# A change to a kernel

A Trainium2 kernel in Tile. Each change is traced through the code before it is run; then its result is given, and at the end why.

## The inputs

From the reference program:

~~~python
D_MODEL = 1024
BATCH = 1
SEQ = 1024
DEPTH = 2
DEC_BATCH = 1
DEC_SEQ = 64
PAST_LEN = 256
CHUNK = 64
Q_BLOCK = 128
N_MEM = 256
MEM_HEADS = 4
MEM_HD = 64
MEM_W = MEM_HEADS * MEM_HD
MIX_W = D_MODEL - MEM_W
RET_HEADS = 6
RET_HD = MIX_W // RET_HEADS
RET_THETA = 10000.0
DIFF_HEADS = 6
DIFF_HD = MIX_W // (2 * DIFF_HEADS)
ROPE_THETA = 500000.0
ROT_DIM = DIFF_HD // 4
D_FF = -(-8 * D_MODEL // (3 * 256)) * 256
ALPHA = (2 * DEPTH) ** 0.25
BETA = (8 * DEPTH) ** -0.25
N_RET = (DEPTH + 1) // 2
N_DIFF = DEPTH // 2
LN_EPS = 1e-5
NEG_INF = -1e30
kernel_name = "chunk_causal_retention_diffattn_memory_encoder_step"
~~~

The reference program's inputs, by name, type and shape:

~~~text
x_prompt: float32 [1, 1024, 1024]
x_sample: float32 [1, 64, 1024]
mem_prompt: float32 [1, 256, 1024]
cache_ret_state: float32 [1, 1, 6, 128, 128]
cache_diff_k: float32 [1, 1, 256, 6, 128]
cache_diff_v: float32 [1, 1, 256, 6, 128]
cache_mem_k: float32 [2, 1, 256, 4, 64]
cache_mem_v: float32 [2, 1, 256, 4, 64]
ret_w_in: float32 [1, 1024, 3328]
ret_gn_g: float32 [1, 768]
diff_w_in: float32 [1, 1024, 2560]
diff_lambda_q1: float32 [1, 64]
diff_lambda_k1: float32 [1, 64]
diff_lambda_q2: float32 [1, 64]
diff_lambda_k2: float32 [1, 64]
diff_subln_g: float32 [1, 128]
w_mem_kv: float32 [2, 1024, 512]
w_o: float32 [2, 1024, 1024]
ln1_g: float32 [2, 1024]
ln1_b: float32 [2, 1024]
w_gate: float32 [2, 1024, 2816]
w_up: float32 [2, 1024, 2816]
w_down: float32 [2, 2816, 1024]
ln2_g: float32 [2, 1024]
ln2_b: float32 [2, 1024]
~~~

## The kernel

This version passes the check below. Parts that the changes do not touch are left out, as marked.

~~~python
import math
from collections import deque
import numpy as np
import concourse.bacc as _bacc
import concourse.bass as bass
import concourse.tile as tile
from concourse import mybir
from concourse.bass_utils import run_bass_kernel_spmd
from concourse.masks import make_identity
F32 = mybir.dt.float32
F32R = mybir.dt.float32r
AF = mybir.ActivationFunctionType
OP = mybir.AluOpType
AX = mybir.AxisListType
D = 1024
# ... lines 16 to 18 left out
KT = D // 128
NM = 256
MH = 4
# ... lines 22 to 24 left out
MIX = HEADS * HD
PAST = 256
CHUNK = 64
DFF = 2816
NFF = DFF // 128
DEPTH = 2
ALPHA = (2 * DEPTH) ** 0.25
EPS = 1e-5
LAM_INIT = 0.8 - 0.6 * math.exp(-0.3)
NEG = -1e30
SETS = ((0, 2, 1, 3, 8), (4, 6, 5, 7))
GROUPS = ((0, 288), (576, 256))
COLS = (32, 160, 320, 448, 576, 704, 832, 960, 0)
# ... lines 38 to 47 stand in the diff
RING_WORDS = 8192
RING_GATE_UP = 7168
SPARE = 6
EXTRA = 6
SPACING = 700
FIRST = 6
LOWLAG = 3000
LNLAG = 2
XTLAG = 1
def steps(text):
    out = []
    for w in text.split():
        op, _, n = w.partition(":")
        out.append((int(n), op))
    return out
STEP = {
    "m": steps("f:3 S:2 T:1 f:2 X:3 S1:2 V:3 f:1 O:4 V2:3 f:8 E:0 S2:2"),
    0: steps("f:3 T:1 S:2 f:1 S1:2 f:2 X:3 V:3 O:4 f:1 f:1 f:1 f:8 E:0 V2:3 S2:2"),
    1: steps("S:2 f:3 X:3 T:1 f:1 f:2 V:3 S1:2 f:1 f:8 E:0 O:4 V2:3 S2:2"),
}
STEP["w"] = STEP[1]
STEP["s"] = steps("S:2 f:3 X:3 f:1 f:2 V:3 S1:2 f:1 T:1 f:8 E:0 O:4 V2:3 S2:2")
RAWS = 2
NT4 = 12
NS2 = 10
def constants():
    f = np.float32
    pos = np.concatenate([np.arange(SEQ), PAST + np.arange(SAMP), np.zeros(64)]).astype(f)
    def angles(theta, rot):
        half = rot // 2
        inv = np.exp(f(-math.log(theta)) * np.arange(half, dtype=f) * f(2.0) / f(rot)).astype(f)
# ... lines 79 to 101 left out
class Weights:
    def __init__(self, kern):
        self.k = kern
        self.raws = []
        self.by_tag = {}
        self.units = []
        self.place = []
        self.slot = {}
        self.done_at = {}
        self.raw = {}
        self.raw_at = {}
        self.next_raw = 0
        self.next_split = 0
# ... lines 115 to 123 left out
        self.low_on_pool = set()
        self.before_split = {}
        self.released = set()
        self.dest = {}
        self.late = {}
        self.wait_xt = set()
    def add_raw(self, loads, tag="raw"):
        j = len(self.raws)
        if j < FIRST:
            tag = "raw" if j < RAWS else "first"
        same = self.by_tag.setdefault(tag, [])
        depth = SPARE if tag == "spare" else RAWS
        before = same[-depth] if tag != "first" and len(same) >= depth else None
# ... lines 137 to 142 stand in the diff
        self.raws.append([load, "own", None, -1, 0])
        self.late[j] = len(self.units)
        return j
    def add_unit(self, cols, raws, src, x=None, after_split=None, after_low=None):
        u = len(self.units)
        self.units.append((cols, raws, src, after_split, after_low))
        for j in raws:
            self.raws[j][3] = u
        if x is None:
            w = 2 * cols
            if self.ptr < RING_GATE_UP < self.ptr + w:
                self.ptr = RING_GATE_UP
# ... lines 155 to 158 left out
            self.place.append(("ring", self.ptr, sorted(before - {-1})))
            self.ptr += w
        else:
            before = {self.x_owner[x]}
            self.x_owner[x] = u
            self.place.append(("extra", x, sorted(before - {-1})))
        return u
    def add(self, loads, cols=512, extra=None, tag="raw"):
        j = self.add_raw(loads, tag)
        return [self.add_unit(cols, [j], lambda e=e: self.raw[j][:, e, :cols], extra[e] if extra else None)
                for e in range(2)][0]
    def emit_raw(self):
        j = self.next_raw
        k = self.k
        loads, tag, _, _, spot = self.raws[j]
        if tag == "own":
            raw = None
            loads()
            loads = []
        elif tag == "spare":
            raw = k.spare(spot)
        elif tag == "raw":
            raw = k.rawp.tile([128, 2, 512], F32, name=f"raw{j}", tag="raw", bufs=RAWS)
        else:
            raw = k.t4([128, 2, 512], name="raw")
        for view, src in loads:
            k.nc.sync.dma_start(view(raw), src)
        self.raw[j] = raw
        self.raw_at[j] = k.pe
        self.next_raw += 1
    def raw_ok(self):
        j = self.next_raw
        if j < FIRST:
# ... lines 192 to 201 stand in the diff
        kind, at, before = self.place[u]
        if kind == "extra" and not self.x_ready:
            return False
        if u in self.wait_xt and not self.k.xt_free:
            return False
        return all(v in self.done_at and self.k.pe - self.done_at[v] >= lag for v in before)
    def storage(self, u):
        kind, at, _ = self.place[u]
        cols = self.units[u][0]
        k = self.k
        if kind == "ring" and at >= RING_GATE_UP:
            return k.ring_end[:, at - RING_GATE_UP:at - RING_GATE_UP + 2 * cols].rearrange("p (a n) -> p a n", a=2)
        if kind == "ring":
            return k.ring[:, at:at + 2 * cols].rearrange("p (a n) -> p a n", a=2)
        if at < 4:
            if at // 2 not in self.x_tiles:
                self.x_tiles[at // 2] = k.h9([128, 2, 2, 512], F32R, "wx")
            return self.x_tiles[at // 2][:, at % 2]
        if at not in self.x_tiles:
            self.x_tiles[at] = k.t4([128, 2, 512], F32R, "wx")
        return self.x_tiles[at]
    def need(self, raws, u):
# ... lines 224 to 229 stand in the diff
            if self.next_raw <= max(raws):
                self.emit_raw()
    def prepare(self, u):
        f = self.before_split.pop(u, None)
        if f:
            self.need(self.units[u][1], u)
            f()
    def emit_split(self):
        u = self.next_split
        k = self.k
        cols, raws, src, after_split, _ = self.units[u]
        self.need(raws, u)
# ... lines 242 to 245 left out
        self.slot[u] = s
        self.next_split += 1
        self.high_at.append(k.pe)
# ... lines 249 to 251 left out
        if u + 1 in self.before_split and (k.xt_free or u + 1 not in self.wait_xt):
            self.prepare(u + 1)
    def emit_low(self):
        u = self.next_low
        s = self.slot[u]
        cols, raws, src, _, after_low = self.units[u]
        e = self.k.nc.gpsimd if cols == 384 or u in self.low_on_pool else self.k.nc.vector
        v = src()
        e.tensor_tensor(s[:, 1], v, s[:, 0].bitcast(F32), op=OP.subtract)
# ... lines 261 to 265 left out
    def pump(self):
# ... lines 267 to 269 left out
        if self.next_low < self.next_split and k.pe - self.high_at[self.next_low] >= LOWLAG:
            self.emit_low()
        u = self.next_split
        if u >= len(self.place) or k.pe - self.last < SPACING:
# ... lines 274 to 276 left out
        j = max(self.units[u][1])
        if j not in self.raw or k.pe - self.raw_at[j] < 3500:
            return
        self.emit_split()
    def get(self, u):
        while self.next_split <= u:
            assert self.free(self.next_split, 0), (u, self.next_split)
            self.emit_split()
        while self.next_low <= u:
            self.emit_low()
        return self.slot[u]
# ... lines 288 to 290 left out
class Kern:
    def __init__(self, tc, ins, outs):
# ... lines 293 to 298 left out
        self.xt_free = False
        self.W = Weights(self)
        self.pending = deque()
    def mm(self, out, l, r, start, stop, n, fp32=False, chain=False):
        self.nc.tensor.matmul(out, l, r, start=start, stop=stop, skip_group_check=chain)
# ... lines 304 to 308 left out
    def s2(self, shape, dt=F32, name="s2"):
        self.cnt = getattr(self, "cnt", 0) + 1
        return self.s2p.tile(shape, dt, name=f"{name}_{self.cnt}", tag="s2", bufs=NS2)
    def t4(self, shape, dt=F32, name="t4"):
        self.cnt = getattr(self, "cnt", 0) + 1
        return self.t4p.tile(shape, dt, name=f"{name}_{self.cnt}", tag="t4", bufs=NT4)
# ... lines 315 to 317 left out
    def sm(self, shape, tag, bufs, dt=F32):
        self.cnt = getattr(self, "cnt", 0) + 1
        return self.smp.tile(shape, dt, name=f"{tag}_{self.cnt}", tag=tag, bufs=bufs)
    def ps(self, shape, tag="A"):
        self.cnt = getattr(self, "cnt", 0) + 1
        return self.psp.tile(shape, F32, name=f"ps{tag}_{self.cnt}", tag=tag, bufs=2)
    def split_h(self, h, src):
        self.nc.scalar.activation(h, src, AF.Copy)
    def split_l(self, l, src, h):
        self.nc.vector.tensor_tensor(l, src, h.bitcast(F32), op=OP.subtract)
# ... lines 328 to 333 left out
    def rows(self, k, part, c, n):
        return self.xt[k // 4][:, k % 4, part, c:c + n]
    def plan_weights(self):
        W = self.W
# ... lines 338 to 340 left out
        def u2(u, a, b):
            return lambda raw: raw[:, u, a:b]
        self.u_kv, self.u_mq, self.u_head, self.u_wo = {}, {}, {}, {}
        self.u_p, self.u_d = {}, {}
        def kv(l):
            src = i["w_mem_kv"][l]
            for k in range(0, KT, 2):
                b = W.add([(lambda raw: raw, src[k * 128:(k + 2) * 128, :].rearrange("(u p) n -> p u n", p=128))])
                for e in range(2):
                    self.u_kv[l, k + e] = (b + e, 0)
        def layer(l):
# ... lines 352 to 354 left out
            for k in range(0, KT, 4):
                b = W.add([(lambda raw: raw.rearrange("p u (e n) -> p (u e) n", e=2),
# ... lines 357 to 359 left out
            for h in range(HEADS):
                for k in range(0, KT, 2):
# ... lines 362 to 364 left out
                    for e in range(2):
                        src = win[(k + e) * 128:(k + e + 1) * 128, :blocks * MIX]
                        src = src.rearrange("p (b n) -> p b n", b=blocks)[:, :, h * 128:(h + 1) * 128]
                        loads.append((lambda raw, e=e: raw[:, e, :blocks * 128].rearrange("p (b n) -> p b n", b=blocks), src))
                    b = W.add(loads, blocks * 128, extra)
# ... lines 370 to 373 left out
            for g in range(len(SETS)):
                for half in range(2):
                    for k in range(0, KT, 2):
                        b = W.add([(lambda raw: raw,
                                    wo[k * 128:(k + 2) * 128, half * 512:(half + 1) * 512].rearrange("(u p) n -> p u n", p=128))])
                        for e in range(2):
                            self.u_wo[l, g, half, k + e] = (b + e, 0)
# ... lines 381 to 389 left out
    def plan_gate_up(self, l):
        W = self.W
        raws, sums = {}, {}
        def raw(name, ff, tag):
            src = self.i[name][l][:, ff * 128:(ff + 1) * 128].rearrange("(k p) n -> p k n", p=128)
            return W.add_raw([(lambda raw: raw.rearrange("p u (k n) -> p (u k) n", k=4), src)], tag)
        def part(ff, which, half):
            return W.raw[raws[ff][which]][:, half, :]
        def combine(ff):
            tt = self.nc.gpsimd.tensor_tensor
            s1, s2 = (self.s2([128, 512], name="sum") for _ in range(2))
            sums[ff] = s1, s2
            tt(s1, part(ff, 1, 0), part(ff, 1, 1), op=OP.add)
            tt(s2, s1, part(ff, 0, 0), op=OP.subtract)
            tt(part(ff, 1, 0), part(ff, 0, 0), part(ff, 1, 0), op=OP.subtract)
        def combine4(ff):
            self.nc.gpsimd.tensor_tensor(sums[ff][1], part(ff, 0, 1), sums[ff][1], op=OP.subtract)
        def first(ff):
            raws[ff] = raw("w_gate", ff, "raw"), raw("w_up", ff, "t4")
            g, u = raws[ff]
            self.u_p[l, ff, 1] = W.add_unit(512, [g, u], lambda: part(ff, 0, 0), after_split=lambda: combine(ff))
        def last(ff):
            g, u = raws[ff]
            self.u_p[l, ff, 3] = W.add_unit(512, [g], lambda: sums[ff][1])
            self.u_p[l, ff, 4] = W.add_unit(512, [u], lambda: part(ff, 1, 1))
        for ff in range(NFF + 1):
            if ff == 1:
                last(0)
            if ff < NFF:
                first(ff)
            if ff > 1:
                last(ff - 1)
            if ff < NFF:
                g, u = raws[ff]
                self.u_p[l, ff, 2] = W.add_unit(512, [g], lambda ff=ff: part(ff, 0, 1))
                self.u_p[l, ff, 6] = W.add_unit(512, [u], lambda ff=ff: sums[ff][1], after_low=lambda ff=ff: combine4(ff))
                self.u_p[l, ff, 7] = W.add_unit(512, [u], lambda ff=ff: part(ff, 1, 0))
# ... lines 427 to 433 stand in the diff
        return self.room[j // 3][:, at:at + 2, :]
    def plan_down(self, l):
        W = self.W
        w = self.i["w_down"][l]
        tt = self.nc.gpsimd.tensor_tensor
        def block(f, odd, half):
# ... lines 440 to 452 stand in the diff
                W.before_split[u] = before
            if p in (3, 2):
                W.low_on_pool.add(u)
# ... lines 456 to 508 stand in the diff
        n = self.ncol(t)
        if halves:
            pts = [self.ps([128, 4, 128], tag) for tag in ("pj", "A")]
        else:
            pt = self.ps([128, KT, 128], "S")
            pts = [pt[:, 0:4], pt[:, 4:8]]
        for k in range(KT):
            self.tr(pts[k // 4][:, k % 4, :n], src[:n, k * 128:(k + 1) * 128], self.ident[:n, :n])
        return pts if halves else pt
    def to_xt(self, t, src, halves=False):
        n = self.ncol(t)
        pt = self.transposed(t, src, halves)
        if t == 8:
            self.XS = self.t4([128, KT, 128], F32R, "XS")
        for e in range(2) if halves else (None,):
            self.put_xt(t, pt[:, :, :n] if e is None else pt[e][:, :, :n], e)
    def put_xt(self, t, pt, half=None):
        n = self.ncol(t)
        if t == 8:
            ks = slice(0, KT) if half is None else slice(4 * half, 4 * half + 4)
# ... lines 529 to 535 left out
        for e in range(2) if half is None else (half,):
            src = pt if half is not None else pt[:, 4 * e:4 * e + 4]
# ... lines 538 to 540 left out
    def own_tiles(self, g):
        if g == 0:
            big = {p: self.h9([128, 2, 4, 288], F32R, f"T{p}") for p in (6, 7)}
            low = [self.t4([128, 3, 288], F32R, "T4") for _ in range(2)]
            last = self.t4([128, 2, 288], F32R, "T4k")
            return big, low, last
        return {p: [self.t4([128, 4, 256], F32R, f"T{p}") for _ in range(2)] for p in (6, 7, 4)}
    def own(self, p, g, part, k, cs):
        t = self.T[g]
        if g == 1:
            return t[p][part][:, k, cs]
        big, low, last = t
        if p != 4:
            return big[p][:, part, k, cs]
        return last[:, part, cs] if k == 3 else low[part][:, k, cs]
    def moving(self, p, g, part, k):
        c, n = GROUPS[g]
        if p in (6, 7, 4):
            return self.own(p, g, part, k, slice(0, n))
        rows, second = {1: (k, 0), 2: (4 + k, 0), 3: (4 + k, 1), 5: (k, 1)}[p]
        return self.rows(rows, part, c + second * n, n)
    def pair(self, ta, tb, X):
# ... lines 563 to 572 left out
        cs = slice(at, at + n)
        y12, y22, t1, t2, t4 = (self.s2([128, 512], name="opd")[:, :4 * n].rearrange("p (k n) -> p k n", k=4)
# ... lines 575 to 577 left out
        nc.vector.tensor_tensor(t1, y12, pa[:, 0:4], op=OP.subtract)
        nc.vector.tensor_tensor(t2, y22, t1, op=OP.subtract)
# ... lines 580 to 583 left out
        nc.vector.tensor_tensor(t4, pa[:, 4:8], t2, op=OP.subtract)
        nc.vector.tensor_tensor(y12, y22, y12, op=OP.subtract)
# ... lines 586 to 591 left out
        for src, p in ((t2, 6), (y12, 7), (t4, 4)):
            for ks in (slice(0, 4),) if p != 4 or g else (slice(0, 3), 3):
                h, l = (self.own(p, g, e, ks, cs) for e in range(2))
                self.split_h(h, src[:, ks])
                self.split_l(l, src[:, ks], h)
    def proj(self, t, n, unit, out, mark):
        c = col(t)
        def piece(k):
            u, off = unit(k)
            s = self.W.get(u)
# ... lines 602 to 611 left out
            if mark and (k == KT - 1 or unit(k + 1)[0] != u):
                self.W.done(u)
        return [lambda k=k: piece(k) for k in range(KT)]
    def merge_sample(self, pj, n):
        tmp = self.s2([64, n], name="mrg")
        self.nc.scalar.activation(tmp, pj[0:64, :n], AF.Copy)
        self.nc.vector.tensor_tensor(tmp, pj[64:128, :n], tmp, op=OP.add)
# ... lines 619 to 623 left out
    def ln_stats(self, t, X):
        nc = self.nc
        n = self.ncol(t)
# ... lines 627 to 631 left out
        nc.vector.tensor_scalar(mv[:n, 2:3], mv[:n, 1:2], EPS, None, op0=OP.add)
        return mv, self.rstd(mv[:n, 2:3], n)
    def ln_apply(self, t, X, g, b, stats, parts=1):
        nc = self.nc
        n = self.ncol(t)
        mv, r = stats
        w = D // parts
        for e in range(parts):
            cs = slice(e * w, (e + 1) * w)
            nc.vector.scalar_tensor_tensor(X[:n, cs], X[:n, cs], mv[:n, 0:1], g[:n, cs], op0=OP.subtract, op1=OP.mult)
            nc.vector.scalar_tensor_tensor(X[:n, cs], X[:n, cs], r[:n], b[:n, cs], op0=OP.mult, op1=OP.add)
    def ln_next(self, q, t, X, g, b, after, parts=1, last=None, lag=1):
        q.append((t, self.ln_stats(t, X[t])))
        while len(q) > (0 if t == last else lag):
            u, st = q.popleft()
            self.ln_apply(u, X[u], g, b, st, parts)
            after(u)
    def load_row(self, src):
        t = self.t4([128, D], name="gb")
        self.nc.sync.dma_start(t, bcast_rows(src, D))
        return t
    def stack_keys(self, ks, pt):
        self.split_h(ks, pt)
        self.nc.vector.tensor_tensor(ks[64:128], pt[64:128], ks[64:128].bitcast(F32), op=OP.subtract)
# ... lines 656 to 659 left out
    def mem_keys(self, ks, kt, dup):
        pt = self.ps([128, MH, 128])
# ... lines 662 to 664 left out
    def mem_cache(self, l):
        nc = self.nc
        ks = self.t4([128, MH, NM], F32R, "KSs")
# ... lines 668 to 670 left out
        for kt in range(2):
# ... lines 672 to 675 left out
            dups.append(d)
# ... lines 677 to 680 left out
    def mem_item(self, l, t, keys, HT):
        nc = self.nc
        n = self.ncol(t)
        s = {}
        def start():
            s["pj"] = self.ps([128, 512], "pj")
            return self.proj(t, 256, lambda k: self.u_mq[l, k], s["pj"][:, :256], t == 8)
        def E():
            src = s["pj"][:, :256] if t < 8 else self.merge_sample(s["pj"], 256)
            s["dup"] = self.s2([128, 512], name="qdup")
            self.dup(s["dup"], src, n, MH)
        def T():
            pt = self.ps([128, MH, 128])
# ... lines 694 to 699 left out
        def S():
            ks = keys[t == 8][0]
            sp = self.ps([128, MH, NM], "S")
            for hd in range(MH):
                self.mm(sp[:n, hd], s["qh"][:, hd, :n], ks[:, hd], True, False, NM)
                self.mm(sp[:n, hd], s["ql"][:, hd, :n], ks[:, hd], False, True, NM)
            s["sp"] = sp
        def S1():
            sp = s["sp"]
            mx = self.sm([128, MH, 3], "mx", 3)
            nc.vector.reduce_max(mx[:n, :, 0], sp[:n], axis=AX.X)
            nc.vector.tensor_scalar(mx[:n, :, 0], mx[:n, :, 0], -0.125, None, op0=OP.mult)
            e = s["e"] = self.h9([128, MH, NM], name="me")
            for hd in range(MH):
                nc.scalar.activation(e[:n, hd], sp[:n, hd], AF.Exp, bias=mx[:n, hd, 0:1], scale=0.125,
# ... lines 715 to 721 left out
        def X():
            pt = self.ps([128, 2, MH, 128], "S")
# ... lines 724 to 729 left out
        def V():
            v = keys[t == 8][1]
            op = self.ps([128, MH, 128])
# ... lines 733 to 739 left out
        return {"start": start, "E": E, "T": T, "S": S, "S1": S1, "S2": S2, "X": X, "V": V}
# ... lines 741 to 746 left out
    def ret_item(self, h, t, hs, HT):
        nc = self.nc
        n = self.ncol(t)
        s = {}
        def start():
# ... lines 752 to 758 left out
            s["pj"] = self.ps([128, 512], "pj")
            return self.proj(t, 512, lambda k: self.u_head[0, h, k], s["pj"], t == 8)
        def E():
# ... lines 762 to 766 left out
            tt = self.s2([128, 512], name="rtt")
# ... lines 768 to 771 left out
            t4 = tt[:n, 256:512].rearrange("p (a b c) -> p a b c", a=2, b=2)
# ... lines 773 to 790 left out
        def S():
            w = s["w"]
            sp = self.ps([128, 128])
            self.mm(sp[:n, :n], w[:, 128:128 + n], w[:, 0:n], True, True, n, fp32=True)
            nc.vector.tensor_tensor(w[:n, 384:384 + n], sp[:n, :n], hs["dm"][:n, :n], op=OP.mult)
        def V():
# ... lines 797 to 848 left out
    def diff_item(self, h, t, hs, HT):
# ... lines 850 to 858 left out
            s["pj"] = self.ps([128, 512], "pj")
# ... lines 860 to 895 left out
        def S():
# ... lines 897 to 902 left out
            for j, (ks, m) in enumerate(chunks):
                sp = self.ps([128, 2, 512], "S")
# ... lines 905 to 946 left out
                pt = self.ps([128, 4, 128], "pj" if q0 else "A")
# ... lines 948 to 956 left out
        def V():
# ... lines 958 to 979 left out
    def mixer(self, l, keys, hooks):
# ... lines 981 to 989 left out
        X = {}
# ... lines 991 to 994 left out
        def get(i, st):
            if 0 <= i < M:
                f = items[i][2].get(st)
                if f:
                    f()
                if st == "O" and items[i][0] == HEADS - 1:
                    self.split_ht(items[i][1], HT)
        for i in range(M):
# ... lines 1003 to 1008 left out
            if kind == "m":
                if t < 8:
                    HT[t] = self.t4([128, KT, 128], name=f"HT{t}")
                else:
                    HT[t] = self.ht8p.tile([128, KT, 64], F32, name=f"HT8_{l}", tag="ht8", bufs=1)
            q = deque(it["start"]())
            def fill(m):
                for _ in range(m):
                    if q:
                        q.popleft()()
            fill(1 if t == 0 else 0)
            late = l == 1 and i > 9 and items[i - 1][1] == 8 and items[i - 1][0] != "w"
            for lag, op in STEP["m" if kind == "m" else "s" if late else "w" if kind == "w" else l]:
                if op == "f":
                    fill(lag)
                else:
                    get(i - lag, op)
                    if op == "O":
                        while self.pending:
                            self.pending.popleft()()
            fill(8)
        return X
    def split_ht(self, t, HT):
        if t == 8:
            self.XS = self.t4([128, KT, 128], F32R, "XS")
        self.put_xt(t, HT[t])
    def x_src(self, l, t):
        n = self.ncol(t)
        if l:
            return self.spill[l, t]
        return self.i["x_prompt"][0, t * 128:(t + 1) * 128, :] if t < 8 else self.i["x_sample"][0]
    def wo_item(self, l, g, t, half, X):
        nc = self.nc
        n = self.ncol(t)
        cs = slice(half * 512, (half + 1) * 512)
        s = {}
        def start():
            if half == 0:
                X[t] = self.t4([128, D], name=f"X{t}")
                nc.sync.dma_start(X[t][:n], self.x_src(l, t))
            s["pj"] = self.ps([128, 512], "pj")
            return self.proj(t, 512, lambda k: self.u_wo[l, g, half, k], s["pj"], t == SETS[g][-1])
        def E():
            pj = s["pj"]
            nc.vector.scalar_tensor_tensor(X[t][:n, cs], X[t][:n, cs], ALPHA, pj[:n], op0=OP.mult, op1=OP.add)
            if t == 8:
                nc.vector.tensor_tensor(X[t][:n, cs], pj[64:128], X[t][:n, cs], op=OP.add)
        return {"start": start, "E": E}
    def wo(self, l, X):
        nc = self.nc
        q = deque()
        g, b = self.load_row(self.i["ln1_g"][l]), self.load_row(self.i["ln1_b"][l])
        self.T = {}
        todo = deque()
        passes = [(0, 1), (1, 0), (1, 1)]
        def after(u):
            nc.gpsimd.dma_start(self.mid[l, u], X[u][:self.ncol(u)])
            if u == 8 or u in (2, 3, 6, 7):
                todo.append((step, lambda: self.pair(8 if u == 8 else u - 2, u, X)))
        step = 0
        for st, half in passes:
            for t in SETS[st]:
                it = self.wo_item(l, st, t, half, X)
# ... lines 1072 to 1074 left out
                if half:
                    self.ln_next(q, t, X, g, b, after, last=SETS[1][-1])
                elif q:
                    u, stt = q.popleft()
                    self.ln_apply(u, X[u], g, b, stt)
                    after(u)
                if todo and todo[0][0] < step:
                    todo.popleft()[1]()
                step += 1
        self.t4_raws = True
        self.pending.extend(f for _, f in todo)
    def gate_up(self, l):
        nc = self.nc
        W = self.W
        tags = ["pj", "A"]
# ... lines 1090 to 1093 left out
        def bank():
            st["i"] += 1
            return self.ps([128, 512], tags[st["i"] % 2])
        def product(ff, p, g, start, last):
            n = w[g]
            u = self.u_p[l, ff, p]
            sl = W.get(u)
            out = s[ff, {1: "c1", 6: "c1", 5: "c1", 3: "c1", 2: "c2", 7: "c3", 4: "c3"}[p], g][:, :n]
            for k in range(4):
                wh, wl = sl[:, 0, k * 128:(k + 1) * 128], sl[:, 1, k * 128:(k + 1) * 128]
                xh, xl = self.moving(p, g, 0, k), self.moving(p, g, 1, k)
                self.mm(out, wh, xh, start and k == 0, False, n, chain=True)
                self.mm(out, wh, xl, False, False, n, chain=True)
                self.mm(out, wl, xh, False, k == 3, n, chain=True)
            if last:
                W.done(u)
# ... lines 1110 to 1113 left out
        def P1(ff, g, last=True):
            s[ff, "c1", g] = bank()
            product(ff, 1, g, True, last)
            nc.scalar.activation(tile(ff, "s1", g), s[ff, "c1", g][:, :w[g]], AF.Copy)
        def P2(ff, g, last=True):
            s[ff, "c2", g] = bank()
            product(ff, 2, g, True, last)
            a = tile(ff, "s1", g)
            nc.vector.tensor_tensor(a, s[ff, "c2", g][:, :w[g]], a, op=OP.add)
            nc.scalar.activation(a, a, AF.Silu)
        def P6(ff, g, last=True):
            product(ff, 6, g, False, last)
            nc.scalar.activation(tile(ff, "s2", g), s[ff, "c1", g][:, :w[g]], AF.Copy)
        def P7(ff, g, last=True):
            if ff == 0:
                s[ff, "c3", g] = bank()
            else:
                if (ff, "S") not in s:
                    s[ff, "S"] = self.ps([128, 2, 512], "S")
                s[ff, "c3", g] = s[ff, "S"][:, g]
            product(ff, 7, g, True, last)
        def P5(ff, g, last=True):
            product(ff, 5, g, False, last)
            a = tile(ff, "s4", g)
            nc.scalar.activation(a, s[ff, "c1", g][:, :w[g]], AF.Copy)
            nc.vector.tensor_tensor(a, s[ff, "c3", g][:, :w[g]], a, op=OP.add)
        def P3(ff, g, last=True):
            product(ff, 3, g, False, last)
# ... lines 1142 to 1144 left out
        def P4(ff, g, last=True):
            product(ff, 4, g, False, last)
            a, b = tile(ff, "s1", g), tile(ff, "s2", g)
            nc.vector.tensor_tensor(b, s[ff, "c3", g][:, :w[g]], b, op=OP.add)
# ... lines 1149 to 1151 left out
        later = deque()
        def store(dst, src):
            later.append([6, dst, src])
        def flush(all=False):
            for x in later:
                x[0] -= 1
            while later and (all or later[0][0] <= 0):
                _, dst, src = later.popleft()
                (nc.gpsimd if dst.dtype == F32R else nc.sync).dma_start(dst, src)
        def stage(i):
            return self.ring_end[:, 512 * i:512 * (i + 1)]
        def operands(ff):
            f, odd = ff // 2, ff % 2
            a, b = s[ff, "s1"], s[ff, "s4"]
            hs = self.sm([128, 128], "hn", 3, F32R)
            for e, x in enumerate((a, b)):
# ... lines 1168 to 1170 left out
            store(self.hs[l, odd, f // 4][:, f % 4, :], hs)
            tt = nc.gpsimd.tensor_tensor
            if not odd:
                store(self.ho[l, 1, f], a)
                tt(stage(0), a, b, op=OP.subtract)
# ... lines 1176 to 1178 left out
            tt(stage(1), b0, b, op=OP.add)
            tt(b0, stage(1), a0, op=OP.subtract)
            tt(a0, a, b0, op=OP.subtract)
            for p, x in ((6, b0), (5, stage(1)), (4, b), (3, a0), (2, a)):
                store(self.ho[l, p, f], x)
        def drain(m=0):
            while len(self.pending) > m:
                self.pending.popleft()()
# ... lines 1187 to 1195 left out
        for ff in range(1, NFF + 1):
# ... lines 1197 to 1201 left out
            for P, f in both:
                if f == 0 and ff == 1:
                    P(0, 1)
                elif f < NFF:
                    for g in range(2):
                        P(f, g, g == 1)
                        flush()
        flush(True)
    def down_start(self, l):
# ... lines 1211 to 1214 left out
        self.load_sample(l, 0, 0)
    def load_h(self, l, i):
        p, f = ORDER[i // NF], i % NF
        raw = self.hraw[i] = self.s2([128, 512], name="hr")
        self.nc.sync.dma_start(raw, self.ho[l, p, f])
    def load_sample(self, l, odd, part):
        x = self.hsam[odd, part] = self.s2([128, 4, 128], F32R, "hs")
        n = min(4, NF - 4 * part)
        self.nc.gpsimd.dma_start(x[:, :n], self.hs[l, odd, part][:, :n])
    def split_op(self, i):
        raw = self.hraw.pop(i)
        if i < 2:
            x = self.t4([128, 2, 512], F32R, "hT")
# ... lines 1228 to 1233 left out
        self.split_h(x[:, 0], raw)
        self.split_l(x[:, 1], raw, x[:, 0])
    def down(self, l):
        nc = self.nc
        W = self.W
        self.new_end(F32R)
        self.xt = None
        self.cnt += 1
        self.room = [self.xtp.tile([128, NF + SPARE, 512], F32, name=f"room{e}_{self.cnt}", tag="xt", bufs=2) for e in range(2)]
        self.xt_free = True
        self.hslots = [self.h9([128, 2, 2, 512], F32R, "hT") for _ in range(2)]
        X = {}
# ... lines 1246 to 1254 stand in the diff
            x = X[t][:, half * 512:(half + 1) * 512]
            if first:
                nc.vector.scalar_tensor_tensor(x, x, ALPHA, ps, op0=OP.mult, op1=OP.add)
            else:
                nc.vector.tensor_tensor(x, ps, x, op=OP.add)
        def take_sample(half, ps, first):
            x = X[8][:64, half * 512:(half + 1) * 512]
            if first:
                nc.vector.scalar_tensor_tensor(x, x, ALPHA, ps[0:64], op0=OP.mult, op1=OP.add)
            else:
                nc.vector.tensor_tensor(x, ps[0:64], x, op=OP.add)
            nc.vector.tensor_tensor(x, ps[64:128], x, op=OP.add)
# ... lines 1267 to 1277 stand in the diff
            s = W.get(self.u_d[l, p, f])
            wh, wl = s[:, 0], s[:, 1]
            h = self.hop[ORDER.index(p) * NF + f]
            c = slice(128 * pair, 128 * pair + 128)
            self.mm(out, h[:, 0, c], wh, start, False, 512, chain=True)
            self.mm(out, h[:, 0, c], wl, False, False, 512, chain=True)
            self.mm(out, h[:, 1, c], wh, False, stop, 512, chain=True)
        def sample(f, odd, unit, out):
            s = W.get(unit)
            x = self.hsam[odd, f // 4][:, f % 4, :]
            self.mm(out, x, s[:, 0], f == 0, False, 512)
            self.mm(out, x, s[:, 1], False, f == NF - 1, 512)
        done = {"load": 2, "split": 0}
        def ahead(i, loads, splits):
            while done["split"] < min(7 * NF, i + splits):
                k = done["split"]
                if done["load"] <= k:
                    self.load_h(l, done["load"])
                    done["load"] += 1
                self.split_op(k)
                done["split"] += 1
            while done["load"] < min(7 * NF, i + loads):
                self.load_h(l, done["load"])
                done["load"] += 1
# ... lines 1302 to 1314 stand in the diff
            if kind == "S":
                out = [self.ps([128, 2, 512], "S") for _ in range(2)]
                return [out[0][:, 0], out[0][:, 1], out[1][:, 0], out[1][:, 1]]
            return [self.ps([128, 512], t) for t in ("pj", "pj", "A", "A")]
        V = None
        ahead(0, 3, 2)
# ... lines 1321 to 1331 stand in the diff
            whole = NF if p != 2 else NF - TAIL
            for f in range(whole):
# ... lines 1334 to 1341 stand in the diff
                        ahead(i, 6, 3)
                    elif pair == 3 and self.pending and p in (3, 2):
                        self.pending.popleft()()
                if sam:
                    sample(f, odd, self.u_d[l, unit, f], sp)
                    if f == NF - 1:
                        take_sample(half, sp, first)
                    if unit != p:
                        W.done(self.u_d[l, unit, f])
                W.done(self.u_d[l, p, f])
        ahead(7 * NF, 7 * NF, 7 * NF)
        for f in range(whole, NF):
            sample(f, odd, self.u_d[l, unit, f], sp)
        take_sample(half, sp, first)
        norm(8)
        for pair in range(4):
            for f in range(whole, NF):
                product(2, f, pair, dps[pair], False, f == NF - 1)
                if pair == 3:
# ... lines 1361 to 1368 stand in the diff
        i = self.i
        const = self.constp
        self.ident = const.tile([128, 128], F32, name="ident")
        mem = []
        for a in range(2):
            m = self.t4([128, D], name="mem")
            nc.sync.dma_start(m, i["mem_prompt"][0, a * 128:(a + 1) * 128, :])
            mem.append(m)
        self.plan_weights()
        make_identity(nc, self.ident)
        for _ in range(FIRST):
            self.W.emit_raw()
        xs = {}
        def load_x(t):
            xs[t] = self.t4([128, D], name=f"x{t}")
            nc.sync.dma_start(xs[t][:self.ncol(t)], self.x_src(0, t))
# ... lines 1385 to 1394 left out
        self.spill = {(1, t): self.drp.tile([self.ncol(t), D], F32, name=f"spill{t}") for t in range(9)}
        self.mid = {(l, t): self.drp.tile([self.ncol(t), D], F32, name=f"mid{l}_{t}") for l in range(DEPTH) for t in range(9)}
        self.ho = {(l, p, f): self.drp.tile([128, 512], F32, name=f"ho{l}_{p}_{f}")
                   for l in range(DEPTH) for p in ORDER for f in range(NF)}
        self.hs = {(l, odd, j): self.drp.tile([128, 4, 128], F32R, name=f"hs{l}_{odd}_{j}")
                   for l in range(DEPTH) for odd in range(2) for j in range(3)}
        mT = [self.h9([128, 4, 2, NM], F32R, "mT") for _ in range(2)]
        for a in range(2):
            pt = self.ps([128, KT, 128], "S")
# ... lines 1404 to 1412 left out
        for l in range(2):
            ks = self.t4([128, MH, NM], F32R, "KSm")
            v = self.s2([128, 2, 256], name="Vm")
            pjs = [self.ps([128, 512], "pj") for _ in range(2)]
            for k in range(KT):
                u, _ = self.u_kv[l, k]
                s = self.W.get(u)
# ... lines 1420 to 1426 left out
                if l == 0 and k % 2 == 1:
                    load_x(k // 2)
            for a in range(2):
# ... lines 1430 to 1432 left out
                rows = slice(a * 128, (a + 1) * 128)
# ... lines 1434 to 1436 left out
            if l == 0:
                keys0 = (ks, v)
                for t in range(4):
                    self.to_xt(t, xs[t])
                    load_x(t + 4)
                load_x(8)
# ... lines 1443 to 1450 left out
        for j, nm in enumerate(("diff_lambda_q1", "diff_lambda_k1", "diff_lambda_q2", "diff_lambda_k2")):
# ... lines 1452 to 1458 left out
        nc.vector.tensor_tensor(self.nlam, ld[:, 1:2], ld[:, 0:1], op=OP.subtract)
        nc.vector.tensor_scalar(self.nlam, self.nlam, -LAM_INIT, None, op0=OP.add)
        for l in range(DEPTH):
            if l == 0:
                kp = keys0
            else:
                ks = self.t4([128, MH, NM], F32R, "KSm")
# ... lines 1466 to 1475 left out
            hooks[3].append(cache)
            hooks[5].append(lambda keys=keys: keys["fin"]())
            for j, f in enumerate(list(self.pending)):
                hooks[1 + j].append(f)
            self.pending.clear()
            X = self.mixer(l, keys, hooks)
# ... lines 1482 to 1485 left out
def build(shapes, out_shapes):
    nc = _bacc.Bacc("TRN2", target_bir_lowering=False, num_devices=1)
    ins = {k: nc.dram_tensor(f"in_{k}_dram", s, F32, kind="ExternalInput").ap() for k, s in shapes.items()}
    outs = [nc.dram_tensor(f"out_{j}_dram", s, F32, kind="ExternalOutput").ap() for j, s in enumerate(out_shapes)]
    with tile.TileContext(nc) as tc:
        kern = Kern(tc, ins, outs)
        with tc.tile_pool(name="const", bufs=1) as kern.constp, \
                tc.tile_pool(name="xt", bufs=1) as kern.xtp, \
                tc.tile_pool(name="ring", bufs=1) as kern.ringp, \
                tc.tile_pool(name="raw", bufs=RAWS) as kern.rawp, \
                tc.tile_pool(name="t4", bufs=NT4) as kern.t4p, \
                tc.tile_pool(name="h9", bufs=2) as kern.h9p, \
                tc.tile_pool(name="ht8", bufs=1) as kern.ht8p, \
                tc.tile_pool(name="s2", bufs=NS2) as kern.s2p, \
                tc.tile_pool(name="sm", bufs=2) as kern.smp, \
                tc.tile_pool(name="ps", bufs=2, space=bass.MemoryType.PSUM) as kern.psp, \
# ... lines 1502 to 1505 left out
def kernel(**inputs):
    arrays = {k: np.asarray(v) for k, v in inputs.items()}
    arrays.update(constants())
    out_shapes = [(1, SEQ, D), (1, SAMP, D), (1, 1, HEADS, HD, HD), (1, 1, HEADS, HD, HD),
# ... lines 1510 to 1514 left out
~~~

## The check

Each version is built for the chip and then run in the instruction-level simulator with its race detector on. The run must end, and the outputs must be finite and agree with the reference within bounds. A version can fail by a data race, a semaphore race, a deadlock, NaN or inf, wrong values, a read of memory that it has not written, or a refusal by the build. The simulator fills memory that was never written with NaN and refuses most reads of bytes that still belong to an earlier tile. Tile gives a tile its slot at its first write; tiles of one tag take their slots in the order in which the code first writes them, while other ready work may be reordered; a deadlock over slots is found when the kernel is built.

## Change 1, to the kernel above

~~~diff
--- before.py
+++ after.py
@@ -38,10 +38,10 @@
 PAIRS = ((0, 2), (1, 3), (4, 6), (5, 7))
 FIRSTS = tuple(a for a, _ in PAIRS)
 SECONDS = tuple(b for _, b in PAIRS)
-ORDER = (1, 7, 6, 5, 4, 3, 2)
+ORDER = (1, 5, 6, 7, 4, 3, 2)
 NF = NFF // 2
-TAKES = {7: ((1, 0, True), (1, 1, True)), 1: ((0, 0, True),), 6: ((1, 0, False),),
-         5: ((0, 1, True), (1, 1, False)), 4: ((1, 0, False),), 3: ((0, 1, False),), 2: ((0, 0, False),)}
+TAKES = {1: ((0, 0, True),), 5: ((0, 1, True), (1, 1, True)), 6: ((0, 1, False), (1, 1, False), (1, 0, True)),
+         7: ((1, 1, False),), 4: ((1, 0, False),), 3: ((0, 1, False),), 2: ((0, 0, False),)}
 TAIL = 5
 def col(t):
     return COLS[t]
@@ -137,6 +137,7 @@
         spot = len(same) % depth
         same.append(j)
         self.raws.append([loads, tag, before, -1, spot])
+        self.late[j] = len(self.units)
         return j
     def add_into(self, load):
         j = len(self.raws)
@@ -192,10 +193,12 @@
             return True
         if j >= len(self.raws) or (self.raws[j][1] == "t4" and not self.k.t4_raws):
             return False
-        if self.raws[j][1] == "spare" and not self.k.xt_free:
+        if self.raws[j][1] == "spare" and not (self.k.xt_free and self.next_split >= self.late[j] - 8):
             return False
         if self.raws[j][1] == "own":
-            return self.k.xt_free and self.next_split >= self.late[j] - 4
+            return self.k.xt_free and self.next_split >= self.late[j] - 8
+        return self.spare_free(j)
+    def spare_free(self, j):
         before = self.raws[j][2]
         return before is None or before in self.released or self.next_low > self.raws[before][3]
     def free(self, u, lag):
@@ -224,6 +227,8 @@
         while self.next_raw <= max(raws):
             while not self.raw_ok():
                 if self.raws[self.next_raw][1] == "own" and self.k.xt_free:
+                    break
+                if self.raws[self.next_raw][1] == "spare" and self.spare_free(self.next_raw):
                     break
                 assert self.next_low < self.next_split, (u, self.next_raw)
                 self.emit_low()
@@ -427,7 +432,7 @@
                 self.u_p[l, ff, 5] = W.add_unit(512, [u], lambda ff=ff: sums[ff][0])
     def chain(self, f):
         return self.room[0][:, f, :]
-    def b11(self, f):
+    def b12(self, f):
         return self.room[1][:, f, :]
     def spare(self, j):
         at = NF + 2 * (j % 3)
@@ -440,13 +445,18 @@
             return w[(2 * f + odd) * 128:(2 * f + odd + 1) * 128, half * 512:(half + 1) * 512]
         def load(v, src):
             return (lambda raw: raw[:, v, :], src)
-        def own(f):
-            return W.add_into(lambda: self.nc.sync.dma_start(self.b11(f), block(f, 0, 0)))
-        def pairs(odd, half):
-            out = {}
-            for f in range(0, NF, 2):
-                out[f] = [load(v, block(f + v, odd, half)) for v in range(min(2, NF - f))]
-            return out
+        def own(f, place, *which):
+            return W.add_into(lambda: self.nc.sync.dma_start(place(f), block(f, *which)))
+        def pairs(odd, half, tag="raw"):
+            made = {}
+            def get(f):
+                if f - f % 2 not in made:
+                    g = f - f % 2
+                    made[g] = W.add_raw([load(v, block(g + v, odd, half)) for v in range(min(2, NF - g))], tag)
+                return made[f - f % 2]
+            return get
+        def part(j, f):
+            return lambda: W.raw[j][:, f % 2, :]
         def unit(p, f, raws, src, before=None, **kw):
             u = self.u_d[l, p, f] = W.add_unit(512, raws, src, **kw)
             if before:
@@ -456,53 +466,45 @@
             if p != 1 or f >= 4:
                 W.wait_xt.add(u)
             return u
-        held = {}
-        todo = pairs(0, 0)
+        def sub(out, a, b):
+            return lambda: tt(out(), a(), b(), op=OP.subtract)
+        own11 = {}
+        first = pairs(0, 0)
         for f in range(NF):
+            c = lambda f=f: self.chain(f)
             if f < 4:
-                if f % 2 == 0:
-                    held[f] = W.add_raw(todo[f])
-                j = held[f - f % 2]
-                unit(1, f, [j], lambda j=j, f=f: W.raw[j][:, f % 2, :])
+                j = first(f)
+                unit(1, f, [j], part(j, f))
             else:
-                held[f] = own(f)
-                unit(1, f, [held[f]], lambda f=f: self.b11(f))
+                own11[f] = own(f, self.chain, 0, 0)
+                unit(1, f, [own11[f]], c)
+                if f < 8:
+                    own11[f - 4] = own(f - 4, self.chain, 0, 0)
         for f in range(NF):
-            if f < 4:
-                held["own", f] = own(f)
-            j = W.add_raw([load(0, block(f, 0, 1)), load(1, block(f, 1, 1))], "spare")
-            def t3(j=j, f=f):
-                c = self.chain(f)
-                raw = W.raw[j]
-                tt(c, raw[:, 1], raw[:, 0], op=OP.subtract)
-                W.released.add(j)
-            unit(7, f, [j], lambda f=f: self.chain(f), t3)
+            c, b = lambda f=f: self.chain(f), lambda f=f: self.b12(f)
+            j = own(f, self.b12, 0, 1)
+            unit(5, f, [j, own11[f]], c, sub(c, b, c))
+        get = pairs(1, 1, "spare")
         for f in range(NF):
-            unit(6, f, [held["own", f] if f < 4 else held[f]], lambda f=f: self.chain(f),
-                 lambda f=f: tt(self.chain(f), self.chain(f), self.b11(f), op=OP.add))
-        todo = pairs(0, 1)
+            c = lambda f=f: self.chain(f)
+            j = get(f)
+            unit(6, f, [j], c, sub(c, part(j, f), c))
+            unit(0, f, [j], lambda f=f: self.b12(f))
+        get = pairs(1, 1, "spare")
         for f in range(NF):
-            if f % 2 == 0:
-                j = W.add_raw(todo[f], "spare")
-            def part(j=j, f=f):
-                return W.raw[j][:, f % 2, :]
-            unit(5, f, [j], lambda f=f: self.b11(f),
-                 lambda f=f, part=part: tt(self.b11(f), part(), self.b11(f), op=OP.subtract))
-            unit(0, f, [j], part)
-        todo = pairs(1, 0)
+            b = lambda f=f: self.b12(f)
+            j = get(f)
+            unit(7, f, [j], b, sub(b, part(j, f), b))
+        get = pairs(1, 0, "spare")
         for f in range(NF):
-            if f % 2 == 0:
-                j = W.add_raw(todo[f], "spare")
-            def part(j=j, f=f):
-                return W.raw[j][:, f % 2, :]
-            unit(4, f, [j], lambda f=f: self.chain(f),
-                 lambda f=f, part=part: tt(self.chain(f), part(), self.chain(f), op=OP.subtract))
+            c = lambda f=f: self.chain(f)
+            j = get(f)
+            unit(4, f, [j], c, sub(c, part(j, f), c))
         for p, odd, half in ((3, 1, 1), (2, 1, 0)):
-            todo = pairs(odd, half)
+            get = pairs(odd, half)
             for f in range(NF):
-                if f % 2 == 0:
-                    j = W.add_raw(todo[f])
-                unit(p, f, [j], lambda j=j, f=f: W.raw[j][:, f % 2, :])
+                j = get(f)
+                unit(p, f, [j], part(j, f))
     def ncol(self, t):
         return 128 if t < 8 else 64
     def transposed(self, t, src, halves):
@@ -1246,9 +1248,11 @@
         lq = deque()
         todo = deque()
         ln = {}
-        def load_x(t):
-            X[t] = self.t4([128, D], name=f"X{t}")
-            nc.gpsimd.dma_start(X[t][:self.ncol(t)], self.mid[l, t])
+        def load_x(t, half):
+            if t not in X:
+                X[t] = self.t4([128, D], name=f"X{t}")
+            cs = slice(half * 512, (half + 1) * 512)
+            nc.sync.dma_start(X[t][:self.ncol(t), cs], self.mid[l, t][:, cs])
         def load_rows():
             ln["g"], ln["b"] = self.load_row(self.i["ln2_g"][l]), self.load_row(self.i["ln2_b"][l])
         def take(t, half, ps, first):
@@ -1267,11 +1271,17 @@
         def after(u):
             n = self.ncol(u)
             if l == DEPTH - 1:
-                q = nc.gpsimd if u in SECONDS else nc.sync
-                q.dma_start(self.o[0][0, u * 128:(u + 1) * 128, :] if u < 8 else self.o[1][0], X[u][:n])
+                dst = self.o[0][0, u * 128:(u + 1) * 128, :] if u < 8 else self.o[1][0]
+                spills.append([2 if u in SECONDS else 0, lambda: nc.sync.dma_start(dst, X[u][:n])])
             else:
-                nc.gpsimd.dma_start(self.spill[l + 1, u], X[u][:n])
                 self.pending.append(lambda: self.to_xt(u, X[u], True))
+                spills.append([2, lambda: nc.gpsimd.dma_start(self.spill[l + 1, u], X[u][:n])])
+        spills = deque()
+        def flush(now=False):
+            for x in spills:
+                x[0] -= 1
+            while spills and (now or spills[0][0] <= 0):
+                spills.popleft()[1]()
         def norm(t, last=None):
             self.ln_next(lq, t, X, ln["g"], ln["b"], after, 2 if l == DEPTH - 1 and last else 1, last)
         def product(p, f, pair, out, start, stop):
@@ -1302,13 +1312,17 @@
         chores = {}
         def chore(p, f, fn):
             chores.setdefault((p, f), []).append(fn)
-        for j, t in enumerate(FIRSTS + (8,) + SECONDS):
-            chore(1, 1 + j, lambda t=t: load_x(t))
-        chore(1, 2, lambda: self.load_sample(l, 0, 1))
-        chore(1, 6, lambda: self.load_sample(l, 0, 2))
+        for j, t in enumerate(FIRSTS + (8,)):
+            chore(1, 4 + j, lambda t=t: load_x(t, 0))
+            chore(5, 2 * j, lambda t=t: load_x(t, 1))
+        for j, t in enumerate(SECONDS):
+            chore(5, 1 + 2 * j, lambda t=t: load_x(t, 1))
+            chore(6, 1 + 2 * j, lambda t=t: load_x(t, 0))
+        for j in (1, 2):
+            self.load_sample(l, 0, j)
         chore(4, 2, load_rows)
         for j in range(3):
-            chore(4, 1 + 3 * j, lambda j=j: self.load_sample(l, 1, j))
+            chore(7, 1 + 3 * j, lambda j=j: self.load_sample(l, 1, j))
         for j, t in enumerate(SECONDS):
             chore(3, 1 + 2 * j, lambda t=t: norm(t))
         def banks(kind):
@@ -1321,11 +1335,12 @@
         for k, p in enumerate(ORDER):
             if p == 1:
                 V = banks("V")
-            dps = V if p in (1, 6, 5) else banks("S")
-            sam = {1: (0, 1, 0, True), 5: (0, 0, 1, True), 3: (1, 3, 1, False), 2: (1, 2, 0, False)}.get(p)
+            if p != 4:
+                dps = V if p in (1, 6) else banks("S")
+            sam = {1: (0, 1, 0, True), 6: (0, 0, 1, True), 3: (1, 3, 1, False), 2: (1, 2, 0, False)}.get(p)
             if sam:
                 odd, unit, half, first = sam
-                sp = self.ps([128, 2, 512], "S")[:, 0] if p in (1, 5) else self.ps([128, 512], "pj")
+                sp = self.ps([128, 2, 512], "S")[:, 0] if p in (1, 6) else self.ps([128, 512], "pj")
             def end(pair):
                 for which, e, fresh in TAKES[p]:
                     take(PAIRS[pair][which], e, dps[pair], fresh)
@@ -1334,8 +1349,9 @@
                 i = k * NF + f
                 for fn in chores.get((p, f), ()):
                     fn()
+                flush()
                 for pair in range(4):
-                    product(p, f, pair, dps[pair], f == 0 and p not in (6, 5), f == NF - 1 and p not in (1, 6))
+                    product(p, f, pair, dps[pair], f == 0 and p not in (6, 4), f == NF - 1 and p not in (1, 7))
                     if f == NF - 1:
                         end(pair)
                     if pair == 1:
@@ -1361,8 +1377,10 @@
                     W.done(self.u_d[l, 2, f])
             end(pair)
             norm(FIRSTS[pair], FIRSTS[3])
+            flush()
             if self.pending:
                 self.pending.popleft()()
+        flush(True)
         self.xt_free = False
     def run(self):
         nc = self.nc
~~~

### Trace

1. Hunks in order.
- `ORDER` becomes (1,5,6,7,4,3,2); `TAKES` is rewritten.
- `add_raw` records `late[j]`; `raw_ok` gates "spare" and "own" raws at `late - 8`; `spare_free` is split out; `need` gains a break for spares.
- `b11` is renamed `b12`, still `room[1][:, f, :]`.
- `plan_down`: new `own`, `pairs`, `part`, `sub`; units 1 (from f=4), 5, 0 and 7 get new sources in `chain` (`room[0]`) and `b12`, while 6 and 4 stay in `chain`.
- `load_x` loads half tiles (t4 tag) on `nc.sync`.
- `after` defers the stores through `spills` and `flush`.
- Chores move; `load_sample(l, 0, 1/2)` runs up front (s2 tag); odd samples move to pass 7.
- PSUM: `dps`, `sam`, `sp` and the start/stop flags change.

2. Algebra. With B11=block(0,0), B12=block(0,1), B21=block(1,0), B22=block(1,1), the weights are:
- p1 = B11
- p5 = B12−B11 (`sub(c, b, c)`)
- p6 = B22−(B12−B11) = B22−B12+B11, as in the old code
- p7 = B22−B12 (`sub(b, part, b)`)
- p4 = B21−chain, as in the old code
- unit 0 = B12.

The old targets were C11=P1+P2, C12=P1+P6+P5+P3, C21=P7+P1+P6+P4 and C22=P7+P1+P6+P5. New takes:
- C11: V=P1, then P2.
- C12: P5 (fresh), V=P1+P6, P3.
- C22: P5 (fresh), V, P7.
- C21: V (fresh), then the S banks.

`if p != 4` keeps pass 7's banks. Pass 4 starts with `start` false, so they hold P7+P4. All four sums match the old ones, and each half has one fresh take, which comes first.

3. PSUM flags. Pass 1 starts V and pass 6 continues it. Pass 5 uses the separate S banks. The Trainium skill, PSUM, says that the hardware allows a synchronised read of a partial sum in the middle of a group, which covers the takes after passes 1 and 7 on the chip; `product` issues its matmuls with `chain=True`, that is with `skip_group_check`. Each `dps[pair]` is a whole 512-column fp32 bank.

4. PSUM slots of tag S (`bufs=2`).
- Pass 1: `sp` takes one slot and is released by `take_sample`.
- Pass 5: takes two slots, released by `end`.
- Pass 6: `sp` takes one.
- Passes 7 and 4: share two.
- Passes 3 and 2: two each.

V holds pj×2 and A×2 until pass 6 ends. The next pj user is `sp` in pass 3. No more than two S tiles are ever live.

5. X halves. The first read of each half against its load:
- FIRSTS half 0 is loaded at pass 1, f=4..7, and tile 8 at f=8; all are read at f=10.
- FIRSTS half 1 is loaded at pass 5, f=0,2,4,6; SECONDS half 1 at f=1,3,5,7; both are read at f=10.
- X[8] half 1 is loaded at pass 5, f=8, and read in pass 6.
- SECONDS half 0 is loaded at pass 6, f=1..7, and read at f=10.

`take_sample` touches only `[:64]`, which is the part loaded. `norm` starts in pass 3, after the last SECONDS take in pass 4.

6. `own11`. For f=4..7, both `own11[f]` and `own11[f-4]` are made, and f=8..10 make their own. All 11 chain rows are loaded before `sub(c, b, c)`, because `need` emits every raw up to `max(raws)`.

7. Does an in-place `sub` overwrite a row before the earlier unit's low half reads it? `prepare(u+1)` runs at the end of `emit_split(u)`, while `emit_low` lags by `LOWLAG`. Reuse distances:
- chain(f), unit 1 to unit 5: 11 units.
- chain(f), unit 5 to unit 6: at least 11 units.
- `b12(f)`, unit(0,f) to unit(7,f): 21−f units, so at least 11 (f=10).

The ring holds `RING_WORDS` 8192 / 1024 = 8 units. `free` demands `v in self.done_at` for the unit 8 places back. `done` follows `get`, which emits all lows up to that unit. So splitting u means the lows through u−8 are emitted, and `prepare(u+1)` needs only low(u−10). The ring size closes this.

8. Spare slots. `depth = SPARE` = 6, and `spot = len(same) % 6`. Each layer makes 6+6+6 = 18 spare raws.
- `spare(5)` covers rows 15..16 of 17 in `room[1]`, clear of the 11 `b12` rows.
- A slot is reloaded only when `next_low > raws[before][3]`. For the pass-6 pairs that is unit(0,g+1), later than both `sub` reads.
- The `need` break could bypass `xt_free` only for units outside `wait_xt`. Of the down units, only p=1 with f<4 are outside it, and they use the "raw" tag.

9. Can `assert self.next_low < self.next_split` fire? Pass 7's first pair waits on pass 6's first pair, whose last unit lies 18 units back. Pass 4's pairs wait on units about 10 back. All of these are already split, so the loop meets `spare_free` first.

10. Ring progress with interleaved units. Pass 6 calls `get(6,f)` and `get(0,f)`, then `done` on both within the same f. `get(0,f)` needs the unit 8 back, (0,f−4), which is done. At f=0 it needs pass-5 units, which are also done.

11. s2 tag, 10 slots. At the start of `down` the live tiles are three `hsam` tiles and `hr` tiles up to `ahead(i, 6, 3)`, at most about four unsplit. That is roughly 7. The even samples are last read in pass 6; the odd ones load at pass 7, f=1,4,7, after those releases. The early `load_sample` calls sit on the GpSimd queue behind the `hs` stores, which `flush(True)` in `gate_up` has already emitted. Tile orders that DRAM read after the stores.

12. t4 tag, 12 slots. The nine X tiles now arrive later than before (the last at pass 5, f=7). `load_rows` stays at pass 4. The deferred spill keeps X[u] live for two more flushes. `to_xt` needs `XS`, possibly while those X tiles are held. Nine X plus two rows plus the `hT` tile in `self.keep` comes to 12; `XS` comes only in the tail, after the last uses of the first SECONDS X tiles. The early `hT` tile of i=1 was released in pass 1. Part of `split_op` and `put_xt` is left out. The final `flush(True)` empties `spills` before the next layer allocates.

13. Moved DMAs. `load_x` is fp32 to fp32, so HWDGE is legal. It follows the `mid` store through a tracked DRAM tile. `spills` and `flush` are defined before the first `after`. `dst`, `u` and `n` bind per call. `load_h` follows the new `ORDER` consistently with `ORDER.index(p)`.

14. Weighing. No fault follows from the printed lines. The riskiest new access is the in-place `sub(b, part(j, f), b)` over `b12(10)`, 11 units after unit(0,10) reads it. The `done_at` test in `free`, over the 8-unit ring, closes it. The remaining risk is a slot deadlock on t4 or s2 from queue order, which the counts do not show. A pass is expected.

Verdict before the run: it passes the check (chance of passing: 69 in 100).

### Result

The version passed the check. It also gave the right result on a Trainium2 chip.

## Why change 1 passed

A near version deadlocked:

~~~text
DeadlockException: Deadlock detected!
Tile rt_1676_14122 (needed by I-14123, InstDMACopy from kernel.py::860) is waiting for a slot of tag 'rt' of pool 'sm' (bufs=1); all of that tag's slots are held by rt_1661_14017.
Tile pspj_1431_11667 (needed by I-11689, InstMatmult from kernel.py::308) is waiting for a slot of tag 'pj' of pool 'ps' (bufs=2); all of that tag's slots are held by pspj_1406_11392, pspj_1407_11393.
[cut]
~~~

From that version to this one:

~~~diff
--- before.py
+++ after.py
@@ -485,5 +485,4 @@
             j = own(f, self.b12, 0, 1)
             unit(5, f, [j, own11[f]], c, sub(c, b, c))
-            unit(0, f, [j], b)
         get = pairs(1, 1, "spare")
         for f in range(NF):
@@ -491,4 +490,5 @@
             j = get(f)
             unit(6, f, [j], c, sub(c, part(j, f), c))
+            unit(0, f, [j], lambda f=f: self.b12(f))
         get = pairs(1, 1, "spare")
         for f in range(NF):
@@ -1338,8 +1338,8 @@
             if p != 4:
                 dps = V if p in (1, 6) else banks("S")
-            sam = {1: (0, 1, 0, True), 5: (0, 0, 1, True), 3: (1, 3, 1, False), 2: (1, 2, 0, False)}.get(p)
+            sam = {1: (0, 1, 0, True), 6: (0, 0, 1, True), 3: (1, 3, 1, False), 2: (1, 2, 0, False)}.get(p)
             if sam:
                 odd, unit, half, first = sam
-                sp = self.ps([128, 2, 512], "S")[:, 0] if p == 1 else self.ps([128, 512], "pj")
+                sp = self.ps([128, 2, 512], "S")[:, 0] if p in (1, 6) else self.ps([128, 512], "pj")
             def end(pair):
                 for which, e, fresh in TAKES[p]:
~~~

The tightest point is PSUM slot pressure in `down`. `V = banks("V")` takes `("pj", "pj", "A", "A")`, both slots of tag pj (`bufs=2`), at pass 1. Pass 6 continues that accumulation without `start`, and `TAKES[6]` makes its last reads, so both pj slots stay held through passes 1, 5 and 6.

The near version ran the second sample product in pass 5 (`5: (0, 0, 1, True)`) with `sp = self.ps([128, 512], "pj")`. Its first matmul needs a third pj slot. Those slots free only after the pass-6 matmuls, and no reordering of ready work brings these forward: later weight units wrap around the ring onto the places of `unit(0, f, ...)`, which the waiting sample matmuls have not yet read. This fits the message: `pspj_1431_11667` waits for tag 'pj', held by `pspj_1406_11392` and `pspj_1407_11393`, V's two tiles by the counter in the names: after 1407 come two A tiles, the `sp` of pass 1, 13 `hr` tiles, five X tiles and two S tiles, 23 in all, which makes the `sp` of pass 5 number 1431. The 'rt' wait is likely downstream. Tag S offered no way out in pass 5, since `banks("S")` holds both of its slots there.

This version moves the sample, and `unit(0, f, ...)` with it, to pass 6, where `dps` is V and tag S is free: `if p in (1, 6)` takes `sp` from S. The next pj request is pass 3, after V's release. The rule comes from the code and the message: live tiles of one tag cannot exceed `bufs`.

The trace in hindsight. The forecast was right. Step 4 decided it: V holds both pj slots "until pass 6 ends", and `sp` comes from S in passes 1 and 6. The trace nevertheless named another access as riskiest. Step 9 is false in "whose last unit lies 18 units back": that raw's last unit is unit(0,1), position 3 of pass 6's 22 units, and unit(7,0) is position 22, so 19 back; the conclusion stands. Step 8's "unit(0,g+1)" does not hold for the last pair, g=10, which has one block and ends at unit(0,10); its conclusion stands too. Step 7 assumed eight ring places, resting on left-out placement lines. Steps 11 and 12 rested on estimates and left-out parts of `split_op` and `put_xt`. The completed build settles the t4 and s2 slot doubt.

To carry over. When passes are reordered around a PSUM accumulation that stays open across several of them, list for each tag the live tiles in every pass against `bufs`. Check that any side product in those passes draws from a tag with a free slot.
